# A change to a kernel

A Trainium2 kernel in raw Bass. Each change is traced through the code before it is run; then its result is given, and at the end why.

## The inputs

From the reference program:

~~~python
D_MODEL = 1024
BATCH = 1
SEQ = 256
DEPTH = 2
GRID_W = 64
CTX_LEN = 256
HEAD_DIM = 64
MIX_WIDTH = D_MODEL
RET_WIDTH = MIX_WIDTH // 4
SSD_WIDTH = MIX_WIDTH // 2
NA_WIDTH = MIX_WIDTH - RET_WIDTH - SSD_WIDTH
RET_HEADS = RET_WIDTH // HEAD_DIM
RET_DK = HEAD_DIM
SSD_HEADS = SSD_WIDTH // HEAD_DIM
SSD_HEADDIM = HEAD_DIM
SSD_GROUPS = 2
SSD_STATE = 64
SSD_CONV = 3
NA_HEADS = NA_WIDTH // HEAD_DIM
NA_WIN_ROWS = 8
NA_WIN_COLS = 16
NA_QBLOCK_COLS = 16
NA_KEY_COLS = NA_QBLOCK_COLS + NA_WIN_COLS
SCAN_CHUNK = 128
N_EXPERTS = 16
N_GROUPS = 4
EXPERTS_PER_GROUP = N_EXPERTS // N_GROUPS
TOP_K = 2
D_EXPERT = D_MODEL // 2
ROPE_BASE = 10000.0
EPS = 1e-6
IN_COLS = 4 * RET_WIDTH + 2 * SSD_WIDTH + 2 * SSD_GROUPS * SSD_STATE + 2 * SSD_HEADS + 3 * NA_WIDTH
SSD_XBC = SSD_WIDTH + 2 * SSD_GROUPS * SSD_STATE
SSD_XB = SSD_WIDTH + SSD_GROUPS * SSD_STATE
kernel_name = "hybrid_prefix_retention_ssd_natten_moe"
~~~

The reference program's inputs, by name, type and shape:

~~~text
x: float32 [1, 256, 1024]
c: float32 [1, 1024]
ctx: float32 [1, 256, 1024]
c_ctx: float32 [1024]
w_mod: float32 [2, 1024, 6144]
b_mod: float32 [2, 6144]
norm_mix: float32 [2, 1024]
norm_ffn: float32 [2, 1024]
w_in: float32 [2, 1024, 3088]
w_out: float32 [2, 1024, 1024]
ret_decay_f: float32 [2, 4]
ret_decay_b: float32 [2, 4]
ssd_conv_w: float32 [2, 3, 768]
ssd_conv_b: float32 [2, 768]
ssd_dt_bias_f: float32 [2, 8]
ssd_dt_bias_b: float32 [2, 8]
ssd_a_log_f: float32 [2, 8]
ssd_a_log_b: float32 [2, 8]
ssd_d: float32 [2, 8]
ssd_norm: float32 [2, 512]
na_q_norm: float32 [2, 64]
na_k_norm: float32 [2, 64]
na_rpb: float32 [2, 4, 15, 31]
router_w: float32 [1024, 16]
router_b: float32 [16]
w_gate: float32 [2, 16, 1024, 512]
w_up: float32 [2, 16, 1024, 512]
w_down: float32 [2, 16, 512, 1024]
~~~

## The kernel

This version passes the check below. Parts that the changes do not touch are left out, as marked.

~~~python
from contextlib import ExitStack
from dataclasses import dataclass
import math
import numpy as np
import concourse.bass as bass
from concourse import mybir
F32 = mybir.dt.float32
U32 = mybir.dt.uint32
I32 = mybir.dt.int32
ALU = mybir.AluOpType
ACT = mybir.ActivationFunctionType
AX = mybir.AxisListType
P = 128
D = 1024
KD = D // P
DEPTH = 2
GRID = 64
CTX = 256
SEQ = 256
TOK = CTX + SEQ
NT = TOK // P
HD = 64
RET_H, SSD_H, NA_H = 4, 8, 4
# ... lines 24 to 40 left out
C_ID, C_LE, C_GT, C_GE, C_LT, C_ONE, C_DRET = (P * i for i in range(7))
C_COS = 7 * P
C_SIN = C_COS + 128
C_TRI = C_SIN + 128
C_IOTA = C_TRI + 16
C_TOK = C_IOTA + P
C_FOLD = C_TOK + 4
N_CONST = C_FOLD + 32
L_BMOD, L_NMIX, L_NFFN, L_CW, L_CB = 0, 48, 56, 64, 82
N_COLP = 88
R_DTB, R_DEC, R_D, R_NQK, R_NORM = 0, 16, 40, 48, 560
N_ROWP = 1072
def shape_constants():
    c = np.zeros((P, N_CONST), np.float32)
    u = np.arange(P)[:, None]
    v = np.arange(P)[None, :]
    c[:, C_ID:C_ID + P] = u == v
    c[:, C_LE:C_LE + P] = u <= v
    c[:, C_GT:C_GT + P] = u > v
    c[:, C_GE:C_GE + P] = u >= v
    c[:, C_LT:C_LT + P] = u < v
    c[:, C_ONE:C_ONE + P] = 1.0
    c[:, C_DRET:C_DRET + P] = SCALE * (1.0 + (u == v))
    inv = (1.0 / (10000.0 ** (np.arange(16, dtype=np.float32) / 16))).astype(np.float32)
    for n in range(2):
        t = np.arange(P) + n * P
        for axis, pos in enumerate((t // GRID, t % GRID)):
            ang = pos[:, None].astype(np.float32) * inv
            for half in range(2):
                at = n * 64 + axis * 32 + half * 16
                c[:, C_COS + at:C_COS + at + 16] = np.cos(ang)
                c[:, C_SIN + at:C_SIN + at + 16] = np.sin(ang) * (1 if half else -1)
    i = np.arange(4)
    c[:, C_TRI:C_TRI + 16] = (i[None, :] < i[:, None]).reshape(1, 16)
    c[:, C_IOTA:C_IOTA + P] = v
    c[:, C_TOK:C_TOK + 4] = u + P * i[None, :] - NO_TOKEN
    c[:, C_FOLD:C_FOLD + 32] = u % 32 == np.arange(32)[None, :]
    return c
def trunk(nc, ins, out):
    x, ctx_in = ins["x"], ins["ctx"]
    es = ExitStack()
    with es:
        sems = {}
        def S(name):
            if name not in sems:
                sems[name] = es.enter_context(nc.semaphore(name))
            return sems[name]
        def per_layer(name, l):
            T = len(tiles(l))
            jobs = in_jobs(l)
# ... lines 91 to 97 stand in the diff
                "vw_dve": 6, "st_pe": 6, "h_dve": 6, "mix_tr": KD, "mixT": KD,
                "diag0": len(segs(l)), "row0": len(segs(l)), "diag1": len(segs(l)), "row1": len(segs(l)),
                "ld_rowp": 16, "ld_bias": 16, "ld_nvw": 16, "nv_pe": NT, "nv_act": NT // 2,
            }
            table.update(dict.fromkeys(("sc_pe", "sl_dve", "mret_dve", "v_pool", "y_pe", "comb_dve", "dx_pool", "yz_dve",
                                        "yss_act", "gn_ms", "gn_rs", "na_out"), T))
            table.update(dict.fromkeys(("mf_dve", "mb_pool", "diag_pe"), 2 * T))
            table.update(dict.fromkeys(("s_pe", "mx_dve", "p_act", "pt_pe", "pt_dve", "pv_pe"), NA_H * T))
            table.update({"turn_pe": KD, "turn_act": KD, "f_stored": 16, "chosen_dve": 1, "pos_pe": 1, "rounds_dve": 1, "order_dve": 1})
            table.update(dict.fromkeys(("mod_turned", "mod_evac", "modA", "pad_zero", "na_ms", "na_rs",
                                        "dt_abs", "dt_ln", "nA_act", "loga", "cum_pe", "ex_act", "row0_pe",
                                        "row1_pe", "rt_pe", "rt_act", "rt_tr", "rt_sig"), 1))
            table.update(dict.fromkeys(("a_ms", "a_rs", "f_ms", "f_rs"), 2))
            return table[name]
        def upto(name, l, n):
            return n + sum(per_layer(name, m) for m in range(l))
        def sb(name, *shape):
            return es.enter_context(nc.sbuf_tensor(name, [P, *shape], F32))
        h = sb("h", NT, D)
        featT = sb("featT", KD, TOK)
        tokA = sb("tokA", NT, D)
        ring = sb("ring", 2, SLOT)
        const = sb("const", N_CONST)
        colp = sb("colp", DEPTH, N_COLP)
        condT = sb("condT", KD, 2)
        silT = sb("silT", KD, 32)
        mod = sb("mod", DEPTH, 48, 2)
        modA = sb("modA", DEPTH, 2, KD, 2)
        rw = sb("rw", KD + 1, NE)
        rb = sb("rb", NE)
        stat = sb("stat", 24)
        stat2 = sb("stat2", 24)
        pw = sb("pw", 64)
        zero8 = sb("zero8", KD)
        slot_i = es.enter_context(nc.sbuf_tensor("slot_i", [P, 2], U32))
        rounds = es.enter_context(nc.sbuf_tensor("rounds", [P, 2 * DEPTH], I32))
        order_i = es.enter_context(nc.sbuf_tensor("order_i", [P, NE], I32))
        ARENA = 30368
        arena = sb("arena", ARENA)
        cursor = [0]
        def carve(*shape):
            n = int(np.prod(shape))
            at = cursor[0]
            cursor[0] += n
            assert cursor[0] <= ARENA
            v = arena[:, at:at + n]
            if len(shape) == 2:
                v = v.rearrange("p (a b) -> p a b", a=shape[0])
            elif len(shape) == 3:
# ... lines 147 to 170 left out
        xpad = carve(6, 2, CTX + 2)
# ... lines 172 to 195 left out
        bias = carve(NA_H, 6, GRID)
# ... lines 197 to 211 left out
        rows = tokA.rearrange("p t d -> p (t d)")
        buffers = [slots[2], slots[3], ring[:, 1, :], slots[4], slots[5], ring[:, 0, :], featT.rearrange("p k c -> p (k c)"), rows]
# ... lines 214 to 255 left out
        ps = es.enter_context(nc.psum_tensor("ps", [P, 8, 512], F32))
        ident = const[:, C_ID:C_ID + P]
# ... lines 258 to 330 left out
        def mod_copy(l, u):
            if l > 0 and u < mods_in_scan(l):
                return tokA[:, u % 4, 768:768 + mod_width(l)]
            at = 512 * (u % 4)
            return featT.rearrange("p k c -> p (k c)")[:, at:at + mod_width(l)]
# ... lines 336 to 350 left out
        def static_pieces():
            p = []
            for l in range(DEPTH):
                if l == 0:
                    p += [("mod", *q) for q in STREAMS[0]]
                p += [("in", l, n) for n in range(N_IN)]
                p += [("mod", *q) for q in STREAMS[l + 1]]
# ... lines 358 to 367 left out
        def use_of(piece):
            kind, l, n = piece
            if kind == "mod":
# ... lines 371 to 463 left out
        def _(sp):
# ... lines 465 to 481 left out
            def layer_rows(l):
                rp = ins["rowp"]
                sp.dma_start(rowp, bass.AP(rp.tensor, l * N_ROWP, [[0, P], [1, N_ROWP]])).then_inc(S("ld_rowp"), 16)
                sp.dma_start(bias.rearrange("p a b c -> p (a b c)"), ins["bias"][l]).then_inc(S("ld_bias"), 16)
            for l in range(DEPTH):
                nt = len(tiles(l))
                mine = [q for q in static_pieces() if l == (max(stream_of(q) - 1, 0) if q[0] == "mod" else q[1])]
                if l > 0:
                    sp.wait_ge(S("up_pe"), (first + R) * NE)
                for m, piece in enumerate(mine):
# ... lines 492 to 500 left out
                    if piece == ("mod", *STREAMS[l + 1][3]):
# ... lines 502 to 553 left out
                        p = i * (N_TURN // 3) + n // 3
                        now, behind = expert_at(p), expert_at(p + (NE - 1))
                        load_behind(n, i * (N_TURN // 3), now)
                        load_behind(n + 1, i * (N_TURN // 3), now)
                        load_behind(n + 2, i * (N_TURN // 3), behind)
                last = expert_at(NE - 1)
                sp.wait_ge(S("gate_pe"), first * NE + more * NE + (NE - 1))
                load_expert(last, 2)
            sp.wait_ge(S("no_row"), 16 * DEPTH)
            for t in range(2):
                sp.wait_ge(S("h_end"), summed(DEPTH - 1, first, R, 1 - t))
                sp.dma_start(out[P * t:P * t + P, :], h[:, 2 + t, :]).then_inc(S("stored"), 16)
            sp.wait_ge(S("stored"), 32)
        @block.tensor
        def _(pe):
            mm = nc.tensor.matmul
            tr = nc.tensor.transpose
            pe.wait_ge(S("ld_const"), 16)
            def piece(q, w=512):
                return slots[slot_of(q)][:, 0:KD * w].rearrange("p (k c) -> p k c", k=KD)
            def turn_mod(l, u):
                w = mod_width(l)
                for f in range(w // P):
                    c = 2 * (u * w // P + f)
                    i = mm(mod_columns(l)[:, c:c + 2], mod_copy(l, u)[:, P * f:P * f + P],
                           const[:, C_FOLD:C_FOLD + 2], start=True, stop=True)
                return i
            def mod_unit(l, u):
                n, c = divmod(u * mod_width(l), 512)
                q = ("mod", *STREAMS[l][n])
                if c == 0:
                    pe.wait_ge(S(f"piece{slot_of(q)}"), landed(q))
                if u >= mod_lag(l):
                    pe.wait_ge(S("mod_row"), upto("mod_row", l, u - mod_lag(l) + 1))
                    turn_mod(l, u - mod_lag(l))
                for k in range(KD):
                    g = 32 * (k % 4)
                    i = mm(mod_row(l, u)[g:g + 32, :], silT[:, k, :], piece(q)[:, k, c:c + mod_width(l)],
                           start=k < 4, stop=k >= 4)
                i.then_inc(S("mod_pe"), 1)
            def mod_end(l):
                n = mod_units(l)
                pe.wait_ge(S("mod_row"), upto("mod_row", l, n))
                for u in range(n - mod_lag(l), n):
                    i = turn_mod(l, u)
                i.then_inc(S("mod_turned"), 1)
            def modulation(l):
                pe.wait_ge(S("sil"), 1)
                for u in range(mod_units(l)):
                    mod_unit(l, u)
# ... lines 604 to 609 stand in the diff
                    pe.wait_ge(S("row1"), upto("row1", l, len(segs(l))))
                for k in blocks:
                    if k >= 4:
                        name = which + ("_evac" if k % 2 == 0 else "_evac_dve")
                        pe.wait_ge(S(name), upto(name, l, (k - 4) // 2 + 1))
                    for j, t in enumerate(ts):
                        i = tr(ps[:, 1 + k % 4, P * t:P * t + P], tokA[:, t, P * k:P * k + P], ident)
# ... lines 617 to 624 stand in the diff
                        w = IN_PIECES[p][2]
                        W = piece(("in", l, p), w)
                    if n == 0 or jobs[n - 1][0] != name and kind != "fold":
                        pe.wait_ge(S(f"piece{slot_of(('in', l, p))}"), landed(("in", l, p)))
                    if n >= 4:
                        a, d = emptied(jobs, n - 3)
                        pe.wait_ge(S("in_act"), upto("in_act", l, a))
                        if d:
                            pe.wait_ge(S("in_dve"), upto("in_dve", l, d))
                    bank = ps[:, n % 4, :]
                    if kind == "f":
# ... lines 636 to 641 stand in the diff
                        for k in range(KD):
                            g = 32 * (k % 4)
                            o = mm(bank[g:g + 32, :], W[:, k, 240:272], featT[:, k, :], start=k < 4, stop=k >= 4)
                    elif kind == "fold":
                        pe.wait_ge(S("in_act"), upto("in_act", l, emptied(jobs, 3)[0]))
                        for t in range(NT):
                            o = mm(bank[:, 16 * t:16 * t + 16], dtT[:, P * t:P * t + P], FOLD16, start=True, stop=True)
                    else:
                        lo, hi = cols_needed(l, name, i)
                        for k in range(KD):
                            o = mm(bank[:, lo:hi], featT[:, k, P * i:P * i + P], W[:, k, lo:hi],
                                   start=k == 0, stop=k == KD - 1)
                    o.then_inc(S("in_pe"), 1)
                    if (name, i) == ("na_qk", 1):
                        turn_scan_operands(l)
                    if (name, i) == ("ret_vg", 1):
                        decay_sums(l)
                    if (name, i) == ("z", tiles(l)[len(tiles(l)) // 2 - 1]):
                        turn_na_operands(l)
            def turn_scan_operands(l):
                pe.wait_ge(S("in_dve"), upto("in_dve", l, dve_jobs_done(l, "ret_qk", NT - 1)))
                for n, f in enumerate((4, 0, 1, 2, 3)):
                    pe.wait_ge(S("conv_act"), upto("conv_act", l, {4: 1, 5: 2}.get(f, f + 3)))
                    if n >= 2:
                        pe.wait_ge(S("x_evac"), upto("x_evac", l, n - 1))
                    src = BCT[:, 0, :] if f == 4 else xT[:, f, :]
                    for t in range(NT):
                        i = tr(ps[:, 4 + n % 2, P * t:P * t + P], src[:, P * t:P * t + P], ident)
                    i.then_inc(S("x_tr"), 1)
                for t in range(NT):
                    full = t in tiles(l)
                    if t >= 2:
                        pe.wait_ge(S("rope"), upto("rope", l, t - 1))
                        pe.wait_ge(S("ret_evac"), upto("ret_evac", l, t - 1))
                    for b in range(0 if full else 2, 4):
                        i = tr(ps[:, 6 + t % 2, P * b:P * b + P], qk[:, t, P * b:P * b + P], ident)
                    i.then_inc(S("ret_tr"), 1)
            def turn_na_operands(l):
                jobs = in_jobs(l)
                pe.wait_ge(S("in_dve"), upto("in_dve", l, emptied(jobs, len(jobs))[1]))
                pe.wait_ge(S("ret_evac"), upto("ret_evac", l, NT))
                for t in range(NT):
                    full = t in tiles(l)
                    pe.wait_ge(S("na_norm"), upto("na_norm", l, t + 1))
                    if t >= 2:
                        pe.wait_ge(S("naT_evac"), upto("naT_evac", l, t - 1))
                    for b in range(0 if full else 2, 4):
                        i = tr(ps[:, 6 + t % 2, P * b:P * b + P], nqk[:, t, P * b:P * b + P], ident)
                    i.then_inc(S("naT_tr"), 1)
            def decay_sums(l):
# ... lines 692 to 717 left out
            def scan_tile(l, n, t):
# ... lines 719 to 731 left out
                c = slice(P * t, P * t + P)
                for g in range(2):
                    s = slice(64 * g, 64 * g + 64)
                    mm(ps[:, 6 + g, 0:P], BCT[s, 0, c], BCT[s, 1, c], start=True, stop=True)
                for r in range(RET_H):
                    s = slice(64 * (r % 2), 64 * (r % 2) + 64)
# ... lines 738 to 743 left out
                for d in dirs_of(t):
                    pe.wait_ge(S("h_dve"), upto("h_dve", l, 6))
                    for g in range(2):
                        s = slice(64 * g, 64 * g + 64)
# ... lines 748 to 750 left out
                    for r in range(RET_H):
                        s = slice(64 * (r % 2), 64 * (r % 2) + 64)
# ... lines 753 to 784 left out
            def na_values(l, ts):
                pe.wait_ge(S("ld_nvw"), upto("ld_nvw", l, 16))
                for t in ts:
                    for k in range(KD):
                        i = mm(ps[:, 6 + t // 2, 256 * (t % 2):256 * (t % 2) + 256], featT[:, k, P * t:P * t + P], nvw[:, k, :],
                               start=k == 0, stop=k == KD - 1)
                    i.then_inc(S("nv_pe"), 1)
            def attention(l):
                un = att_units(l)
                pe.wait_ge(S("comb_dve"), upto("comb_dve", l, len(tiles(l))))
                def scores(n):
                    t, hd = un[n]
                    s = slice(64 * (hd % 2), 64 * (hd % 2) + 64)
                    keys = TOK if t >= 2 else CTX
# ... lines 799 to 803 left out
                    if lat:
                        j = 2 - 2 * (t - 2)
                        pe.wait_ge(S("ld_bias"), upto("ld_bias", l, 16))
                        i = mm(ps[:, n % 2, CTX:TOK], ident, bias[:, hd, j:j + 4, :], start=False, stop=True)
                    i.then_inc(S("s_pe"), 1)
                def turn(n):
# ... lines 810 to 814 left out
                    for b in range(nk):
                        i = tr(ps[:, 2 + n % 2, P * b:P * b + P], Pm[:, n % 2, P * b:P * b + P], ident)
# ... lines 817 to 844 left out
            def output(l):
                ts = tiles(l)
                pe.wait_ge(S("na_out"), upto("na_out", l, len(ts)))
                for k in range(KD):
                    if k >= 2:
                        pe.wait_ge(S("mixT"), upto("mixT", l, k - 1))
                    for t in ts:
                        i = tr(ps[:, 6 + k % 2, P * t:P * t + P], tokA[:, t, P * k:P * k + P], ident)
# ... lines 853 to 860 left out
                for t in ts:
                    for half in range(N_OUT):
# ... lines 863 to 865 left out
                        for k in range(KD):
                            i = mm(ps[:, 4 + n % 2, :], featT[:, k, P * t:P * t + P], piece(p)[:, k, :],
# ... lines 868 to 870 left out
            def gate_rows(l, which):
                pe.wait_ge(S(f"diag{which}"), upto(f"diag{which}", l, len(segs(l))))
                if which == 1:
                    pe.wait_ge(S("row0"), upto("row0", l, len(segs(l))))
                for seg in segs(l):
                    for hf in range(2):
                        i = mm(ps[:, 2 * seg + hf, :], ONE, diag[:, seg, 512 * hf:512 * hf + 512],
                               start=True, stop=True)
                i.then_inc(S(f"row{which}_pe"), 1)
            def router(l):
                ts = tiles(l)
                pe.wait_ge(S("f_evac"), upto("f_evac", l, KD // 2))
                pe.wait_ge(S("f_evac_dve"), upto("f_evac_dve", l, KD // 2))
# ... lines 884 to 886 left out
                for k in range(KD):
                    g = 32 * (k % 4)
                    i = mm(ps[g:g + 32, 0, P * ts[0]:TOK], rw[:, k:k + 2, :], featT[:, k, P * ts[0]:TOK],
# ... lines 890 to 896 left out
            def turn_back(l):
                for k in range(KD):
# ... lines 899 to 902 left out
                    for t in tiles(l):
                        i = tr(ps[:, 4 + k % 4, P * t:P * t + P], featT[:, k, P * t:P * t + P], ident)
# ... lines 905 to 911 left out
            def experts(l):
# ... lines 913 to 922 left out
                def turn_x(r, u):
# ... lines 924 to 926 left out
                    for k in range(KD):
                        o = tr(ps[:, 5 + k // 4, P * (k % 4):P * (k % 4) + P], gathered[u % 2][:, P * k:P * k + P], ident)
# ... lines 929 to 955 left out
                def turn_h(r, q):
# ... lines 957 to 959 left out
                    for b in range(plan.columns(q) // P):
                        o = tr(ps[:, 2, P * b:P * b + P], hp[:, P * b:P * b + P], ident)
# ... lines 962 to 985 left out
                    o.then_inc(S("dn_pe"), 1)
                def turn_slots(r):
                    pe.wait_ge(S("row_steps"), r.all * 23 + (n_round * 4 + 26))
                    pe.wait_ge(S("who_dve"), r.heads + (len(units) + 1))
                    for j in range(2):
                        for i in range(T):
                            c = P * (T * j + i)
                            o = tr(ps[:, 7, c:c + P], slot_gate[:, j, i, :], ident)
                    o.then_inc(S("join_pe"), 1)
                def join(r, q):
                    j = plan.joined.index(q)
                    pe.wait_ge(S("slots_act"), n_round + 1)
                    pe.wait_ge(S("y_dve"), r.all * NE + (q + 1))
                    for i in range(T):
                        for half in range(2):
                            s = slice(64 * half, 64 * half + 64)
                            o = mm(joined_sum(i)[:, 512 * half:512 * half + 512], slot_rows[s, j, i, :],
                                   Yb[s, q % 2, 0:512], start=j == 0, stop=j == 1)
                        if j == 1:
                            o.then_inc(S("join_pe"), 1)
                pe.wait_ge(S("row1"), upto("row1", l, len(segs(l))))
                pe.wait_ge(S("turn_act"), upto("turn_act", l, KD))
                for u in range(2):
                    who(round_of(l, rounds_run[-1], 0), u)
                first, R = load_rounds(pe, l)
                rounds_run.append(R)
                with pe.Fori(0, R) as n_round:
                    r = round_of(l, first, n_round)
                    pe.wait_ge(S("round_dve"), r.all + (l + 1))
                    turn_x(r, 0)
                    for q in range(NE):
                        wide(r, q, 0)
                        if q > 0:
                            turn_h(r, q - 1)
                        wide(r, q, 1)
                        u = plan.unit_of(q)
                        if plan.opens(q) and u + 1 < len(units):
                            turn_x(r, u + 1)
                        if plan.opens(q):
                            if plan.joined and u + 1 == len(units):
                                pe.wait_ge(S("slots_act"), n_round + 1)
                            who(r, u + 2)
                        if q == NE - 1:
                            turn_h(r, q)
                        if q > 0:
                            down(r, q - 1)
                        if plan.joined and q == NE - 4:
                            turn_slots(r)
                    down(r, NE - 1)
                    for q in plan.joined:
# ... lines 1036 to 1042 stand in the diff
                attention(l)
                output(l)
                gate_rows(l, 1)
                norm_transpose(l, "f", tiles(l))
                router(l)
                turn_back(l)
                places(l)
                experts(l)
        @block.scalar
        def _(act):
            A = nc.scalar.activation
            chain = [0]
            def link(ins):
                chain[0] += 1
                ins.then_inc(S("act_chain"), 1)
                act.wait_ge(S("act_chain"), chain[0])
            rounds_run = {}
            act.wait_ge(S("ld_cond"), 16)
            act.wait_ge(S("zeroed"), 1)
            A(silT[:, :, 0:2], condT[:, :, :], ACT.Silu).then_inc(S("sil"), 1)
            def mod_rows(l, units):
                for u in units:
                    act.wait_ge(S("mod_pe"), upto("mod_pe", l, u + 1))
                    A(mod_copy(l, u), mod_row(l, u), ACT.Identity).then_inc(S("mod_row"), 1)
            def square_rows(l, which, ts):
                for t in ts:
                    if which == "a" and l > 0:
                        act.wait_ge(S("h_end"), summed(l - 1, *rounds_run[l - 1], NT - 1 - t))
                    elif which == "f":
                        act.wait_ge(S("res_dve"), upto("res_dve", l, N_OUT * (t - ts[0] + 1)))
                    A(tokA[:, t, :], h[:, t, :], ACT.Square, accum_out=stat[:, t:t + 1]).then_inc(S(which + "_sq"), 1)
# ... lines 1074 to 1079 stand in the diff
                        c = slice(CTX * seg, CTX * seg + CTX)
                        i = A(featT[:, k, c], ps[:, 1 + k % 4, c], ACT.Identity,
                              scale=modA[:, l, m, k, seg:seg + 1], bias=mod[:, l, 24 * m + k, seg:seg + 1])
                    i.then_inc(S(which + "_evac"), 1)
            def project(l):
                jobs = in_jobs(l)
                act.wait_ge(S("pad_zero"), upto("pad_zero", l, 1))
                for n, (name, kind, i, eng) in enumerate(jobs):
                    if eng != "A":
                        continue
                    if (name, i) == ("ret_vg", 0):
                        convolved(l)
                        softplus(l)
                        turn_scan_operands(l)
                        na_norm(l)
                    if (name, i) == ("z", tiles(l)[0]):
                        act.wait_ge(S("cum_pe"), upto("cum_pe", l, 1))
                        A(EX, ps[:, 4, 0:288], ACT.Exp).then_inc(S("ex_act"), 1)
                    act.wait_ge(S("in_pe"), upto("in_pe", l, n + 1))
                    bank = ps[:, n % 4, :]
                    if kind == "f":
                        if l < DEPTH - 1 or i != 5:
                            A(xpad[:, i, :, 1:CTX + 1], heads(bank, 2), ACT.Identity).then_inc(S("in_act"), 1)
                        else:
                            A(xpad[:, i, 1, 1:CTX + 1], bank[:, CTX:TOK], ACT.Identity).then_inc(S("in_act"), 1)
                    elif kind == "dt":
                        A(dtT, bank, ACT.Identity).then_inc(S("in_act"), 1)
                    elif name == "ret_vg":
                        o = A(ret(XV[:, i, :], HD).rearrange("p g (j c) -> p j g c", j=2),
                              bank[:, 0:256].rearrange("p (j g c) -> p j g c", j=2, g=2), ACT.Identity)
                        if i in tiles(l):
                            o = A(tokA[:, i, 0:256], bank[:, 256:512], ACT.Silu)
                        o.then_inc(S("in_act"), 1)
                    else:
                        A(tokA[:, i, 256:768], bank, ACT.Silu).then_inc(S("in_act"), 1)
                    if (name, i) == ("z", tiles(l)[len(tiles(l)) // 2 - 1]):
                        turn_na_operands(l)
            def convolved(l):
                for n, f in enumerate((4, 5, 0, 1, 2, 3)):
                    act.wait_ge(S("conv_dve"), upto("conv_dve", l, n + 1))
                    dst = xT[:, f, :] if f < 4 else BCT[:, f - 4, :]
                    if f == 5 and l == DEPTH - 1:
                        dst = dst[:, CTX:TOK]
                    A(dst, dst, ACT.Silu).then_inc(S("conv_act"), 1)
            def na_norm(l):
                for t in range(NT):
                    lo = 0 if t in tiles(l) else 256
                    act.wait_ge(S("in_dve"), upto("in_dve", l, dve_jobs_done(l, "na_qk", t)))
                    if t > 0:
                        act.wait_ge(S("na_ss"), upto("na_ss", l, t))
                    A(sq[:, lo:512], nqk[:, t, lo:512], ACT.Square).then_inc(S("na_sq"), 1)
            def turn_scan_operands(l):
                for n, f in enumerate((4, 0, 1, 2, 3)):
# ... lines 1133 to 1136 left out
                    A(dst, src, ACT.Identity).then_inc(S("x_evac"), 1)
                for t in range(NT):
                    lo = 0 if t in tiles(l) else 2
                    act.wait_ge(S("ret_tr"), upto("ret_tr", l, t + 1))
                    A(retT[:, lo:4, P * t:P * t + P], heads(ps[:, 6 + t % 2, :], 4)[:, lo:4, :],
                      ACT.Identity).then_inc(S("ret_evac"), 1)
            def turn_na_operands(l):
                for t in range(NT):
                    lo = 0 if t in tiles(l) else 2
                    act.wait_ge(S("naT_tr"), upto("naT_tr", l, t + 1))
                    A(naT[:, lo:4, P * t:P * t + P], heads(ps[:, 6 + t % 2, :], 4)[:, lo:4, :],
                      ACT.Identity).then_inc(S("naT_evac"), 1)
            def softplus(l):
# ... lines 1150 to 1152 left out
                link(A(dta[:, :, :], dta[:, :, :], ACT.Exp, scale=-1.0))
                A(dta[:, :, :], dta[:, :, :], ACT.Ln, bias=1.0).then_inc(S("dt_ln"), 1)
# ... lines 1155 to 1178 left out
            def na_values(l):
                for b in range(NT // 2):
                    act.wait_ge(S("nv_pe"), upto("nv_pe", l, 2 * b + 2))
                    A(nav[:, 2 * b:2 * b + 2, :], heads(ps[:, 6 + b, :], 2), ACT.Identity).then_inc(S("nv_act"), 1)
            def attention(l):
                for n, (t, hd) in enumerate(att_units(l)):
                    keys = TOK if t >= 2 else CTX
# ... lines 1186 to 1188 left out
                    A(Pm[:, n % 2, 0:keys], ps[:, n % 2, 0:keys], ACT.Exp, bias=nmx[:, n:n + 1],
                      accum_out=nsum[:, n:n + 1]).then_inc(S("p_act"), 1)
                    mod_rows(l + 1, mod_at(l + 1, "unit", n))
            def mixT(l):
                ts = tiles(l)
                lo, hi = P * ts[0], P * ts[-1] + P
                for k in range(KD):
                    act.wait_ge(S("mix_tr"), upto("mix_tr", l, k + 1))
                    A(featT[:, k, lo:hi], ps[:, 6 + k % 2, lo:hi], ACT.Identity).then_inc(S("mixT"), 1)
            def gate_rows(l, which):
                act.wait_ge(S(f"row{which}_pe"), upto(f"row{which}_pe", l, 1))
                for seg in segs(l):
                    A(grow[:, seg, :], flat(2 * seg, 1024), ACT.Identity).then_inc(S(f"row{which}"), 1)
            def affinities(l):
# ... lines 1203 to 1205 left out
                A(affT[:, P * ts[0]:TOK], ps[:, 0, P * ts[0]:TOK], ACT.Identity).then_inc(S("rt_act"), 1)
# ... lines 1207 to 1210 left out
            def turn_back(l):
                ts = tiles(l)
                act.wait_ge(S("f_tr"), upto("f_tr", l, KD))
                sigmoids(l)
                for k in range(KD):
                    act.wait_ge(S("turn_pe"), upto("turn_pe", l, k + 1))
                    A(tokA[:, ts[0]:NT, P * k:P * k + P], heads(ps[:, 4 + k % 4, :], NT)[:, ts[0]:NT, :],
                      ACT.Identity).then_inc(S("turn_act"), 1)
                act.wait_ge(S("turn_act"), upto("turn_act", l, KD))
                act.dma_start(rows_in[l].rearrange("(t p) d -> p t d", p=P), tokA[:, ts[0]:NT, :]
                              ).then_inc(S("f_stored"), 16)
            def experts(l):
# ... lines 1223 to 1228 left out
                def turned_x(r, u):
# ... lines 1230 to 1232 left out
                    A(XT[:, u % 2, :, :], heads(flat(5, 1024), KD), ACT.Identity).then_inc(S("xT_act"), 1)
# ... lines 1234 to 1239 left out
                def turned_h(r, q):
# ... lines 1241 to 1245 left out
                    A(H_[:, 0:n, :], heads(ps[:, 2, 0:P * n], n), ACT.Identity).then_inc(S("hT_act"), 1)
# ... lines 1247 to 1259 left out
                with act.Fori(0, R) as n_round:
# ... lines 1261 to 1263 left out
                    for q in range(NE):
# ... lines 1265 to 1274 left out
                        if plan.joined and q == NE - 4:
                            act.wait_ge(S("join_pe"), n_round * 3 + 1)
                            A(slot_rows.rearrange("p j t s -> p (j t s)"), ps[:, 7, :], ACT.Identity).then_inc(S("slots_act"), 1)
                    if not plan.joined:
                        store(r, NE - 1)
                    for i in range(0 if plan.joined else T):
                        t = t0 + i
                        act.wait_ge(S(f"back{2 * i % 4}"), backs(l, 2 * i, first, n_round))
                        A(tokA[:, t, :], back[2 * i % 4], ACT.Identity, scale=gate2[:, 1, t:t + 1]).then_inc(S("half_act"), 1)
# ... lines 1284 to 1295 left out
                gate_rows(l, 0)
                square_rows(l, "f", tiles(l))
                gate_rows(l, 1)
                norm_evac(l, "f", tiles(l))
                affinities(l)
                turn_back(l)
                experts(l)
        @block.vector
        def _(dve):
            V = nc.vector
            chain = [0]
            def link(ins):
                chain[0] += 1
                ins.then_inc(S("dve_chain"), 1)
                dve.wait_ge(S("dve_chain"), chain[0])
            def after(ins, name, l, n):
                ins.then_inc(S(name), 1)
                dve.wait_ge(S(name), upto(name, l, n))
            def modulation(l):
                dve.wait_ge(S("ld_colp"), 16 * DEPTH)
                dve.wait_ge(S("mod_turned"), upto("mod_turned", l, 1))
                parts = []
                for m in sorted({m for m, _ in STREAMS[l]}):
                    mine = [n for n, q in enumerate(STREAMS[l]) if q[0] == m]
                    b = 4 * STREAMS[l][mine[0]][1]
                    parts.append((m, b, b + 4 * len(mine), 4 * mine[0]))
                cols = heads(mod_columns(l), 48)
                for m, lo, hi, at in parts:
                    i = V.tensor_tensor(mod[:, m, lo:hi, :], cols[:, at:at + hi - lo, :],
                                        spread(colp[:, m, L_BMOD + lo:L_BMOD + hi], 2), ALU.add)
                after(i, "mod_evac", l, 1)
                for m, lo, hi, at in parts:
                    for which, c in ((0, L_NMIX), (1, L_NFFN)):
                        b = 24 * which + 8
                        if lo <= b < hi:
                            i = V.scalar_tensor_tensor(modA[:, m, which, :, :], mod[:, m, b:b + 8, :], 1.0,
                                                       spread(colp[:, m, c:c + 8], 2), ALU.add, ALU.mult)
                i.then_inc(S("modA"), 1)
            def norm_rows(l, which, ts):
                n = len(ts)
                for m, group in enumerate(norm_groups(ts)):
                    a = slice(group[0], group[-1] + 1)
                    dve.wait_ge(S(which + "_sq"), upto(which + "_sq", l, n if m else n - 1))
                    V.tensor_scalar(stat2[:, a], stat[:, a], 1.0 / D, EPS, ALU.mult, ALU.add
                                    ).then_inc(S(which + "_ms"), 1)
                for m, group in enumerate(norm_groups(ts)):
                    dve.wait_ge(S(which + "_rs"), upto(which + "_rs", l, m + 1))
                    for t in group:
                        V.tensor_scalar(tokA[:, t, :], h[:, t, :], stat2[:, t:t + 1], None, ALU.mult
                                        ).then_inc(S(which + "_hn"), 1)
# ... lines 1346 to 1351 stand in the diff
                        c = slice(CTX * seg, CTX * seg + CTX)
                        i = V.tensor_scalar(featT[:, k, c], ps[:, 1 + k % 4, c], modA[:, l, m, k, seg:seg + 1],
                                            mod[:, l, 24 * m + k, seg:seg + 1], ALU.mult, ALU.add)
                    i.then_inc(S(which + "_evac_dve"), 1)
            def project(l):
                jobs = in_jobs(l)
                for n, (name, kind, i, eng) in enumerate(jobs):
                    if eng != "D":
                        continue
                    dve.wait_ge(S("in_pe"), upto("in_pe", l, n + 1))
                    bank = ps[:, n % 4, :]
                    if kind == "fold":
                        dve.wait_ge(S("ld_rowp"), upto("ld_rowp", l, 16))
                        V.tensor_tensor(dtr.rearrange("p (t d) h -> p t (d h)", t=NT), heads(bank[:, 0:64], NT),
                                        repeat(rowp[:, R_DTB:R_DTB + 16], NT), ALU.add).then_inc(S("in_dve"), 1)
                        dve.wait_ge(S("in_dve"), upto("in_dve", l, 1))
                        V.scalar_tensor_tensor(dta[:, :, :], dtr[:, :, :], -1.0, dtr[:, :, :], ALU.mult, ALU.max
                                               ).then_inc(S("dt_abs"), 1)
                        convolve(l)
                        continue
                    lo, hi = cols_needed(l, name, i)
                    dst = {"ret_qk": qk, "na_qk": nqk}[name]
                    V.tensor_copy(dst[:, i, lo:hi], bank[:, lo:hi]).then_inc(S("in_dve"), 1)
                    if (name, i) == ("na_qk", NT - 1):
                        log_decays(l)
                        ret_triangle(l)
                        na_squares(l)
                        chunk_weights(l)
            def convolve(l):
                for n, f in enumerate((4, 5, 0, 1, 2, 3)):
                    dve.wait_ge(S("in_act"), upto("in_act", l, n + 1 + (n >= 2)))
                    full = l < DEPTH - 1 or f != 5
                    dst = heads(xT[:, f, :] if f < 4 else BCT[:, f - 4, :], 2)
                    sg = slice(0, 2) if full else slice(1, 2)
                    w = [colp[:, l, L_CW + 3 * f + j:L_CW + 3 * f + j + 1] for j in range(3)]
                    src = [xpad[:, f, sg, j:j + CTX] for j in range(3)]
                    link(V.tensor_scalar(dst[:, sg, :], src[0], w[0], colp[:, l, L_CB + f:L_CB + f + 1],
                                         ALU.mult, ALU.add))
                    link(V.scalar_tensor_tensor(dst[:, sg, :], src[1], w[1], dst[:, sg, :], ALU.mult, ALU.add))
                    V.scalar_tensor_tensor(dst[:, sg, :], src[2], w[2], dst[:, sg, :], ALU.mult, ALU.add
                                           ).then_inc(S("conv_dve"), 1)
            def na_squares(l):
                ts = tiles(l)
                for t in range(NT):
                    lo = 0 if t in ts else 4
                    dve.wait_ge(S("na_sq"), upto("na_sq", l, t + 1))
                    V.tensor_reduce(rs[:, t, lo:8], heads(sq, 8)[:, lo:8, :], AX.X, ALU.add
                                    ).then_inc(S("na_ss"), 1)
                dve.wait_ge(S("na_ss"), upto("na_ss", l, NT))
                V.tensor_scalar(rs[:, :, 4:8], rs[:, :, 4:8], 1.0 / HD, EPS, ALU.mult, ALU.add)
# ... lines 1402 to 1503 left out
            def scan_tail(l, n):
# ... lines 1505 to 1508 left out
                V.tensor_tensor(y2s, ys, heads(tokA[:, t, 256:768], 2), ALU.mult).then_inc(S("yz_dve"), 1)
# ... lines 1510 to 1521 left out
            def scan_gate(l, n):
# ... lines 1523 to 1528 left out
                V.scalar_tensor_tensor(heads(tokA[:, t, 256:768], 2), y2s, stat2[:, 20:21],
                                       heads(rowp[:, R_NORM:R_NORM + 512], 2), ALU.mult, ALU.mult)
                link(V.tensor_tensor(yr, yr, spread2(var, HD), ALU.mult))
                g = tokA[:, t, 0:256].rearrange("p (j g c) -> p g j c", j=2, g=2)
# ... lines 1533 to 1544 left out
            def attention(l):
                un = att_units(l)
                def maximum(n):
                    keys = TOK if un[n][0] >= 2 else CTX
# ... lines 1549 to 1558 left out
                def normalise(tile):
                    t = tiles(l)[tile]
                    c = slice(NA_H * tile, NA_H * tile + NA_H)
                    dve.wait_ge(S("pv_pe"), upto("pv_pe", l, NA_H * (tile + 1)))
                    link(V.reciprocal(nrec[:, c], nsum[:, c]))
                    o = V.tensor_tensor(heads(tokA[:, t, 768:1024], NA_H), heads(ps[:, 4 + 2 * (tile % 2), 0:256], NA_H),
# ... lines 1565 to 1575 left out
            def gate_diag(l, which):
                for seg in segs(l):
                    c = 24 * which + 16
                    V.tensor_tensor(heads(diag[:, seg, :], KD), repeat(ident, KD),
                                    spread(mod[:, l, c:c + 8, seg], P), ALU.mult).then_inc(S(f"diag{which}"), 1)
            def residual(l):
# ... lines 1582 to 1585 left out
                for t in ts:
                    for half in range(N_OUT):
                        c = slice(512 * half, 512 * half + 512)
# ... lines 1589 to 1709 left out
            def experts(l):
# ... lines 1711 to 1723 left out
                def result(r, q):
# ... lines 1725 to 1728 left out
                    if plan.joined:
                        bank = 4 if q == NE - 1 else 3
                        for half in range(2):
                            s = slice(64 * half, 64 * half + 64)
                            o = V.tensor_tensor(Yb[s, q % 2, 0:512], ps[s, bank, :], grow[s, 1, 512 * half:512 * half + 512], ALU.mult)
                        for g in range(4 if plan.middle(q) else 0):
                            s = slice(32 * g, 32 * g + 32)
# ... lines 1736 to 1804 left out
                def add_rows(n_round):
                    for i in range(T):
# ... lines 1807 to 1809 left out
                        V.scalar_tensor_tensor(tokA[:, t, :], back[q % 4], gate2[:, 0, t:t + 1], tokA[:, t, :], ALU.mult, ALU.add
                                               ).then_inc(S("both_dve"), 1)
                        dve.wait_ge(S("both_dve"), ended(l, first, n_round, i + 1))
                        V.tensor_tensor(tokA[:, t, :], tokA[:, t, :], grow[:, t // 2, :], ALU.mult).then_inc(S("gated_dve"), 1)
                        dve.wait_ge(S("gated_dve"), ended(l, first, n_round, i + 1))
                        V.tensor_tensor(h[:, t, :], h[:, t, :], tokA[:, t, :], ALU.add).then_inc(S("h_end"), 1)
# ... lines 1816 to 1872 left out
        def _(pool):
# ... lines 1874 to 1881 left out
            def rope(l):
                for n, t in enumerate((2, 3)):
# ... lines 1884 to 1890 left out
                    for half in range(2):
                        o, s = slice(16 * half, 16 * half + 16), slice(16 - 16 * half, 32 - 16 * half)
# ... lines 1893 to 1984 left out
            for l in range(DEPTH):
# ... lines 1986 to 1989 left out
                for c in (0, CTX + 1):
# ... lines 1991 to 2029 left out
def _layout(i):
# ... lines 2031 to 2041 left out
    a["bias"] = _bias(np.asarray(i["na_rpb"]))
# ... lines 2043 to 2071 left out
~~~

## The check

Each version is built for the chip and then run in the instruction-level simulator with its race detector on. The run must end, and the outputs must be finite and agree with the reference within bounds. A version can fail by a data race, a semaphore race, a deadlock, NaN or inf, wrong values, a read of memory that it has not written, or a refusal by the build. The simulator fills memory that was never written with NaN and refuses most reads of bytes that still belong to an earlier tile.

## Change 1, to the kernel above

~~~diff
--- before.py
+++ after.py
@@ -91,7 +91,7 @@
             a, d = emptied(jobs, len(jobs))
             table = {
                 "mod_pe": mod_units(l), "mod_row": mod_units(l), "in_pe": len(jobs), "in_act": a, "in_dve": d, "out_pe": N_OUT * T, "res_dve": N_OUT * T,
-                "a_sq": NT, "a_hn": NT, "a_tr": KD, "a_evac": KD // 2, "a_evac_dve": KD // 2, "f_sq": T, "f_hn": T, "f_tr": KD, "f_evac": KD // 2, "f_evac_dve": KD // 2,
+                "a_sq": NT, "a_hn": NT, "a_tr": KD if l == 0 else 2 * KD, "a_evac": KD // 2, "a_evac_dve": KD // 2, "f_sq": T, "f_hn": T, "f_tr": KD, "f_evac": KD // 2, "f_evac_dve": KD // 2,
                 "conv_dve": 6, "conv_act": 6, "x_tr": 5, "x_evac": 5, "ret_tr": NT, "ret_evac": NT, "rope": 2,
                 "na_sq": NT, "na_ss": NT, "na_norm": NT, "naT_tr": NT, "naT_evac": NT,
                 "rf_dve": T + 1, "rb_pool": T + 1, "seg_pe": T + 1, "e_act": T + 1,
@@ -604,6 +604,13 @@
                     if u == 1:
                         norm_transpose(l, "a", range(NT), range(4))
                 mod_end(l)
+            def tiles_turned(l):
+                for t in range(NT):
+                    pe.wait_ge(S("a_hn"), upto("a_hn", l, t + 1))
+                    for k in range(KD):
+                        i = tr(ps[:, k, P * t:P * t + P], tokA[:, t, P * k:P * k + P], ident)
+                        if t % 2 == 1:
+                            i.then_inc(S("a_tr"), 1)
             def norm_transpose(l, which, ts, blocks=range(KD)):
                 pe.wait_ge(S(which + "_hn"), upto(which + "_hn", l, len(ts)))
                 if which == "f":
@@ -617,8 +624,6 @@
                     i.then_inc(S(which + "_tr"), 1)
             def project(l):
                 jobs = in_jobs(l)
-                pe.wait_ge(S("a_evac"), upto("a_evac", l, KD // 2))
-                pe.wait_ge(S("a_evac_dve"), upto("a_evac_dve", l, KD // 2))
                 for n, (name, kind, i, _) in enumerate(jobs):
                     if kind != "fold":
                         p = [q[0] for q in IN_PIECES].index(name)
@@ -636,6 +641,9 @@
                         c = P * (i % 4)
                         lo = 0 if (l < DEPTH - 1 or i != 5) else CTX
                         for k in range(KD):
+                            if n == 0:
+                                evac = "a_evac" if k % 2 == 0 else "a_evac_dve"
+                                pe.wait_ge(S(evac), upto(evac, l, k // 2 + 1))
                             o = mm(bank[:, lo:TOK], W[:, k, c:c + P], featT[:, k, lo:TOK],
                                    start=k == 0, stop=k == KD - 1)
                     elif kind == "dt":
@@ -1036,7 +1044,10 @@
                         join(r, q)
             modulation(0)
             for l in range(DEPTH):
-                norm_transpose(l, "a", range(NT), range(4 if l == 0 else 0, KD))
+                if l == 0:
+                    norm_transpose(l, "a", range(NT), range(4, KD))
+                else:
+                    tiles_turned(l)
                 project(l)
                 scan(l)
                 na_values(l, range(NT - 1))
@@ -1074,6 +1085,16 @@
             def norm_evac(l, which, ts):
                 m = 0 if which == "a" else 1
                 act.wait_ge(S("modA"), upto("modA", l + m, 1))
+                if which == "a" and l > 0:
+                    for seg in range(2):
+                        for k in range(0, KD, 2):
+                            act.wait_ge(S("a_tr"), upto("a_tr", l, KD * seg + k + 1))
+                            c = slice(CTX * seg, CTX * seg + CTX)
+                            i = A(featT[:, k, c], ps[:, k, c], ACT.Identity,
+                                  scale=modA[:, l, m, k, seg:seg + 1], bias=mod[:, l, 24 * m + k, seg:seg + 1])
+                            if seg == 1:
+                                i.then_inc(S("a_evac"), 1)
+                    return
                 for k in range(0, KD, 2):
                     act.wait_ge(S(which + "_tr"), upto(which + "_tr", l, k + 1))
                     for seg in (segs(l) if which == 'f' else [0, 1]):
@@ -1346,6 +1367,16 @@
             def norm_evac(l, which):
                 m = 0 if which == "a" else 1
                 dve.wait_ge(S("modA"), upto("modA", l + m, 1))
+                if which == "a" and l > 0:
+                    for seg in range(2):
+                        for k in range(1, KD, 2):
+                            dve.wait_ge(S("a_tr"), upto("a_tr", l, KD * seg + k + 1))
+                            c = slice(CTX * seg, CTX * seg + CTX)
+                            i = V.tensor_scalar(featT[:, k, c], ps[:, k, c], modA[:, l, m, k, seg:seg + 1],
+                                                mod[:, l, 24 * m + k, seg:seg + 1], ALU.mult, ALU.add)
+                            if seg == 1:
+                                i.then_inc(S("a_evac_dve"), 1)
+                    return
                 for k in range(1, KD, 2):
                     dve.wait_ge(S(which + "_tr"), upto(which + "_tr", l, k + 1))
                     for seg in (segs(l) if which == "f" else [0, 1]):
~~~

### Trace

1. The hunks in the diff's order.
 - Table: `a_tr` becomes 8 for l == 0 and 16 for l == 1.
 - PE: new `tiles_turned`, transposes of `tokA` tile by tile into banks 0 to 7, incrementing `a_tr` on odd tiles.
 - PE `project`: the waits on `a_evac` and `a_evac_dve` are removed before the job loop.
 - PE `project`, kind "f": per-k waits on those two semaphores, when n == 0.
 - PE main loop: l == 1 calls `tiles_turned` in place of `norm_transpose`.
 - ACT `norm_evac`: for "a" and l > 0, even k, bank k, seg outer, increment on seg 1.
 - DVE `norm_evac`: the same for odd k.

2. Counts of `a_tr`. For l = 1, `upto` adds the layer 0 total of 8. In `tiles_turned`, t = 0 gives no increment; t = 1 gives k = 0..7, hence 9..16; t = 2 gives none; t = 3 gives 17..24. The consumers wait for 8 + 8*seg + k + 1: seg 0, k = 0 waits 9; seg 0, k = 7 waits 16; seg 1, k = 0 waits 17; seg 1, k = 7 waits 24. All increments come from PE, whose matmuls complete in program order. Value 9 therefore covers tiles 0 and 1 of bank 0, and 17 covers tiles 2 and 3. The counts agree.

3. Counts of the evacuations. Each engine increments only under `if seg == 1`, four times (k = 0, 2, 4, 6 or 1, 3, 5, 7), equal to `KD // 2`. The new wait in `project` asks for k // 2 + 1: k = 0 gives `a_evac` 1, k = 1 gives `a_evac_dve` 1, k = 7 gives `a_evac_dve` 4. An increment on seg 1 of block k follows seg 0 of the same block on the same engine. `featT[:, k, lo:TOK]` is therefore written before the matmul that reads it.

4. Does the first job reach the new waits? They stand in the branch `if kind == "f"`. `convolve` takes f in the order (4, 5, 0, ...) and waits for `in_act` n + 1 for the first two, so the first ACT job is f = 4. An "f" job with i = 4 has lo = 0 and visits all eight k. Is job 0 itself of that kind? The job list is left out, but `in_act` 1 and 2 being f = 4 and 5 supports it, and the fold waits on `emptied(jobs, 3)`, after f, f, dt. Job 0 writes bank 0 from k = 0, after `a_evac` 1, so both segments of bank 0 have left. Jobs 1 to 3 write banks 1 to 3 after all eight evacuations were awaited. The removed block is replaced for layer 1. In layer 0 the transposes use banks 1 to 4 and job 0 uses bank 0, so that holds too.

5. Old data in banks 0 to 7 when layer 1 begins. The first transpose waits for `a_hn` 5 in total, which needs `a_rs`, `a_sq` and `h_end` of layer 0. ACT and DVE reads for layer 0 stand earlier on those queues, and the rows that reach `h_end` come from the experts' output. The exact banks of `who` are left out; nothing printed shows an open reader.

6. `featT` in layer 1. ACT may now write seg 0 before tile 3 is normalised. The former readers are layer 0's matmuls, with `featT` also among `buffers`; the added rows depend on the expert outputs, so the printed chain through `h_end` covers those matmuls. Loads left out cannot be judged. `modA` and `mod` for l = 1 are covered by `upto("modA", l + m, 1)`.

7. Operands: ACT and DVE read fp32 PSUM with [P, 1] scale and bias, `ps[:, k, c]` is 256 columns of one bank, and each fp32 transpose writes 128 columns of one bank. These are legal. Each transpose has its own columns, and none accumulates.

8. Can two engines be in one bank at once? After t = 1, `a_tr` 9 lets ACT execute `A(featT[:, k, c], ps[:, k, c], ...)` with seg = 0, k = 0: bank 0, columns 0:256, all partitions. PE meanwhile passes to t = 2 and t = 3, whose only wait is `pe.wait_ge(S("a_hn"), upto("a_hn", l, t + 1))`. It then runs `tr(ps[:, k, P * t:P * t + P], ...)`: t = 2, k = 0 writes bank 0, columns 256:384; t = 3 writes 384:512. No wait on `a_evac` or `a_evac_dve` stands in `tiles_turned`, and those increments come only on seg 1 in any case.

9. Does `a_hn` order the two by another route? DVE's `norm_rows` runs before its `norm_evac`, so `a_hn` 4 of the layer precedes any DVE evacuation; it does not follow one. ACT's evacuation produces nothing that DVE's normalisation waits for. Even if tile 2 has been turned earlier, `a_hn` 4 releases t = 3 with no regard to ACT reading seg 0. On the DVE side, its queue reaches seg 0, k = 1 straight after the fourth `a_hn`, which is also what starts PE's eight transposes of t = 3, with k = 1 into bank 1. Thus both pairs, PE with ACT and PE with DVE, are open.

10. Do distinct columns save it? The Trainium skill's page "PSUM — Partial Sum Buffer" states that a TensorE write and a ScalarE or VectorE access on the same bank and 32-partition quadrant raise `PSUM_COLLISION` even at disjoint columns, and that the hardware does not arbitrate. Here all four quadrants are shared. The previous `norm_transpose` filled all tiles of a block before its increment and awaited the evacuation before reusing the bank, so PE and the reader never shared one. The split by segment removes that separation.

11. Weighing. The counts, the moved waits and the featT order close on the printed lines. One fault remains: seg 0 reads by ACT and DVE in bank k, with unordered PE writes of tiles 2 and 3 into the same bank. The engines reach it close together in time. The forecast is a bank conflict in layer 1's input norm; the remaining doubt is whether the detector treats disjoint columns of a bank as a conflict.

Verdict before the run: it fails with a data race (chance of passing: 17 in 100).

### Result

The version failed with a data race.

~~~text
PsumBankConflict: PSUM bank conflict (core 0): Activation READ(ps) and the earlier PE WRITE(ps) both use PSUM bank 0, partitions 0-31, and nothing orders them: the earlier instruction is PE instruction #2180 and engine Activation is only synchronized with PE instructions through #2164.
Prior Instruction I-4309 :  PE Matmult wait:S[a_hn]>=8 out=[dt.float32@ps_set+384:[[4096, 128], [1, 128]]] in=[dt.float32@const_set:[[1332, 128], [1, 128]], dt.float32@tokA_set+3072:[[4096, 128], [1, 128]]] start_tensor_calc=True stop_tensor_calc=True is_transpose=True tile_size=(128, 128) tile_position=(0, 0)  update:S[a_tr]++1
Current Instruction I-7335 : ACT Activation wait:S[a_tr]>=9 out=[dt.float32@featT_set:[[4096, 128], [1, 256]]] in=[dt.float32@ps_set:[[4096, 128], [1, 256]], dt.float32@mod_set+96:[[192, 128], [1, 1]], dt.float32@modA_set+32:[[64, 128], [1, 1]], 0] func=ActivationFunctionType.Identity 
~~~

## Trying a fix

Steps 8 to 10 found this. Activation I-7335, at `a_tr` 9, is synchronized through PE #2164 (t = 1, k = 0); PE #2180, I-4309 at `a_hn` 8, is t = 3 in bank 0. Segments need separate banks, and each bank's paired blocks one wait, on DVE too.

~~~diff
--- before.py
+++ after.py
@@ -609,5 +609,6 @@
                     pe.wait_ge(S("a_hn"), upto("a_hn", l, t + 1))
                     for k in range(KD):
-                        i = tr(ps[:, k, P * t:P * t + P], tokA[:, t, P * k:P * k + P], ident)
+                        at = CTX * (k // 4) + P * (t % 2)
+                        i = tr(ps[:, 4 * (t // 2) + k % 4, at:at + P], tokA[:, t, P * k:P * k + P], ident)
                         if t % 2 == 1:
                             i.then_inc(S("a_tr"), 1)
@@ -1089,7 +1090,8 @@
                     for seg in range(2):
                         for k in range(0, KD, 2):
-                            act.wait_ge(S("a_tr"), upto("a_tr", l, KD * seg + k + 1))
+                            act.wait_ge(S("a_tr"), upto("a_tr", l, KD * seg + k % 4 + 5))
+                            at = CTX * (k // 4)
                             c = slice(CTX * seg, CTX * seg + CTX)
-                            i = A(featT[:, k, c], ps[:, k, c], ACT.Identity,
+                            i = A(featT[:, k, c], ps[:, 4 * seg + k % 4, at:at + CTX], ACT.Identity,
                                   scale=modA[:, l, m, k, seg:seg + 1], bias=mod[:, l, 24 * m + k, seg:seg + 1])
                             if seg == 1:
@@ -1371,7 +1373,8 @@
                     for seg in range(2):
                         for k in range(1, KD, 2):
-                            dve.wait_ge(S("a_tr"), upto("a_tr", l, KD * seg + k + 1))
+                            dve.wait_ge(S("a_tr"), upto("a_tr", l, KD * seg + k % 4 + 5))
+                            at = CTX * (k // 4)
                             c = slice(CTX * seg, CTX * seg + CTX)
-                            i = V.tensor_scalar(featT[:, k, c], ps[:, k, c], modA[:, l, m, k, seg:seg + 1],
+                            i = V.tensor_scalar(featT[:, k, c], ps[:, 4 * seg + k % 4, at:at + CTX], modA[:, l, m, k, seg:seg + 1],
                                                 mod[:, l, 24 * m + k, seg:seg + 1], ALU.mult, ALU.add)
                             if seg == 1:
~~~

Segment 0 fills banks 0 to 3 and segment 1 banks 4 to 7, two blocks per bank. Blocks k and k + 4 share parity, so one engine reads each bank, after PE's last write there. `a_tr` still totals 16; segment 0 waits for 13 to 16, segment 1 for 21 to 24. Job 0 waits for `a_evac` 1, which follows all of ACT's segment 0 reads. The main risk is a left-out user of `featT` or `a_tr`. Chance of passing: 85 in 100.

The patched version passed the check.

The run confirms that separate banks per segment, read by one engine each, end the reported conflict; the patched version was not run on a chip. The patch cures the fault and keeps the turning by tile and the evacuation by segment. It gives up an earlier start: the reads of blocks 0 to 3 wait for four more transposes. No run tested the DVE hunks alone, and no other printed place needs mending.

## Why change 1 failed

The deciding rule is in the message: same bank, same 32 partitions, no order between the two engines. The PSUM page agrees and adds that disjoint columns collide.

The earlier kernel filled a whole block before its increment and waited for the evacuation before reusing the bank.

A chip could meet this fault: the page measured `PSUM_COLLISION` with wrong data for such pairs when their accesses overlap in time, and nothing in the failing version keeps them apart. This kernel on a chip: not run.

The trace in hindsight. Step 8 decided it, naming the same bank and columns as the message; step 2's claim that 9 covers tiles 0 and 1 agrees with #2164. One sentence is false: step 11 says that the moved waits and the `featT` order close on the printed lines, while steps 4 and 6 rest them partly on lines left out. The result settles step 11's doubt: disjoint columns of one bank are flagged. Step 9's order of `norm_rows` before `norm_evac` on DVE rests on left-out lines, and its PE with DVE pair is likely but unnamed by the message. Step 4's job order was inferred from `convolve`, and steps 5 and 6 rested on unprinted readers and loads. The patched version kept the moved waits and passed, so no second fault showed there.

To carry over. When a change lets PSUM readers start on part of what TensorE writes, check that the remaining writes go to other banks (or other quadrants) or are ordered with those reads by a wait, since disjoint columns of one bank do not separate the engines.
